# A change to a kernel

A Trainium2 kernel in Tile. Each change is traced through the code before it is run; then its result is given, and at the end why.

## The inputs

From the reference program:

~~~python
D_MODEL = 1024
BATCH = 1
SEQ = 256
DEPTH = 1
DA_HEADS = 8
DA_HEAD_DIM = 64
DA_V_DIM = 2 * DA_HEAD_DIM
DA_QK_W = DA_HEADS * 2 * DA_HEAD_DIM
DA_V_W = DA_HEADS * DA_V_DIM
Q_BLOCK = 128
DIL_PAIRS = ((128, 1), (512, 4), (2048, 16))
DIL_HEADS_PER_GROUP = 4
DIL_HEADS = DIL_HEADS_PER_GROUP * len(DIL_PAIRS)
DIL_HEAD_DIM = 64
DIL_W = DIL_HEADS * DIL_HEAD_DIM
DIL_OUT_W = DIL_HEADS_PER_GROUP * DIL_HEAD_DIM
N_BRANCH = 2
IN_COLS = 2 * DA_QK_W + DA_V_W + 3 * DIL_W + N_BRANCH * D_MODEL
ROPE_THETA = 500000.0
ROT_DIM = 16
D_FF = 2816
EPS = 1e-6
NEG = -1e30
N_META = 16
D_HY = 512
HY_GROUPS = 8
HY_SHORT = 3
HY_EMB = 33
HY_BANDS = (HY_EMB - 1) // 2
HY_FFN = 64
HY_TARGET = 1e-2
HY_DECAY_HI = 0.3
HY_DECAY_LO = 1.5
D_RG = 1024
RG_HEADS = 8
RG_HEAD_DIM = D_RG // RG_HEADS
RG_CONV = 4
RG_C = 8.0
PEER_HEADS = 8
N_KEYS = 128
N_EXPERTS = N_KEYS * N_KEYS
D_KEY = 256
D_HALF = D_KEY // 2
PEER_TOPK = 16
PEER_CHUNK = 16
D_IN = 3 * D_HY + 2 * D_RG + 2 * D_MODEL
def setup_inputs(seed=0):
    out = dict(first_inputs(seed))
    for name, value in second_inputs(seed + 1).items():
        if name != "x":
            out[name + "_2"] = value
    return out
def setup_inputs(seed=0):
    import zlib
    import numpy as np
    out = dict(_drawn_inputs(seed))
    spreads = {}
    factors = {'g_final_2': 8.287,
     'g_mix_2': 2.815,
     'b_gate_2': 7.675,
     'hy_conv_b_2': 2.895,
     'hy_b1_2': 2.889,
     'hy_freq_2': 8.0,
     'rg_gate_b_2': 27.47,
     'g_ffn_2': 30.728,
     'rg_conv_b_2': 6.03}
    for name, (base, spread) in spreads.items():
        noise = np.random.default_rng([zlib.crc32(name.encode()), seed]).standard_normal(out[name].shape)
        drawn = base * np.exp(spread * noise) if base else spread * noise
        out[name] = __import__('jax').numpy.asarray(drawn.astype(out[name].dtype))
    for name, factor in factors.items():
        out[name] = (out[name] * factor).astype(out[name].dtype)
    return out
~~~

## The kernel

This version passes the check below. Parts that the changes do not touch are left out, as marked.

~~~python
import math
from contextlib import ExitStack
from itertools import chain
import numpy as np
import concourse.bass as bass
from concourse import mybir
from concourse._compat import with_exitstack
F32 = mybir.dt.float32
F32R = mybir.dt.float32r
BF16 = mybir.dt.bfloat16
I32 = mybir.dt.int32
U32 = mybir.dt.uint32
AF = mybir.ActivationFunctionType
ALU = mybir.AluOpType
AX = mybir.AxisListType
PSUM = bass.MemoryType.PSUM
D = 1024
T = 256
META = 16
L = T + META
NFF = 22
EPS = 1e-6
NEG = -1e30
THETA = 500000.0
LAG = 4
SWAP = list(range(8, 16)) + list(range(8)) + list(range(16, 32))
HALVES = (slice(0, 512), slice(512, 1024))
FREE_ACC, FREE_MM = ("tr", "tr", "acc", "acc"), ("tr", "tr", "mm", "mm")
DA_SCALE = 0.125
LAM_INIT = 0.8 - 0.6 * math.exp(-0.3 * 0)
TC = ((0, 91), (91, 91), (182, 90))
NF = L + 1
FC = 91
RAW, NH, NL, AHEAD = 3, 4, 4, 4
MAGIC = 12582912.0
INV2PI = float(np.float32(1.0 / (2.0 * math.pi)))
TWO_PI = 2.0 * math.pi
PI_A = float(np.float32(6.28125))
PI_B = float(np.float32(TWO_PI - 6.28125))
PI_C = float(np.float32(TWO_PI - 6.28125 - float(np.float32(TWO_PI - 6.28125))))
PRE1, PREM, PRE2, MIX, FFN = range(5)
POST1, POSTM, POST2, FINAL = range(4)
def _col_blocks(w, nk, per):
    k, c = w.shape
    a = w.reshape(nk, 128, c // (128 * per), per, 128).transpose(2, 1, 3, 0, 4)
    return a.reshape(-1, 128, 1024)
def _row_blocks(w):
    return w.reshape(-1, 128, 1024)
def _ffn_stream(w_gu, w_down):
    gu = _col_blocks(w_gu, 8, 1)
    dn = _row_blocks(w_down)
    out = []
    for j in range(NFF):
        out += [gu[j], gu[NFF + j]]
        if j:
            out.append(dn[j - 1])
    out.append(dn[NFF - 1])
    return out
GATES_A = 2
MIX_ORDER = [(0, 0), (0, 1), (0, 2), (1, 0), (1, 1), (1, 2)]
def _stream(a):
# ... lines 62 to 71 left out
    gates = [w for c in range(8) for w in (gab[c], gbb[c])]
    for n, (s, g) in enumerate(MIX_ORDER):
        units += [qb[2 * g + s], kb[2 * g + s]]
        if n == 2:
# ... lines 76 to 93 left out
    v = np.concatenate([v[124:], v[:124]], axis=0)
    return units, np.ascontiguousarray(u), np.ascontiguousarray(v)
COLS = {}
def _columns(a):
    parts = []
    n = 0
    def put(name, x):
        nonlocal n
        COLS[name] = n
        n += x.shape[1]
        parts.append(x.astype(np.float32, copy=False))
    def chan(x):
        return np.ascontiguousarray(x.reshape(-1, 128).T)
    def pad(x):
        return np.concatenate([x, np.zeros((128 - x.shape[0], x.shape[1]), np.float32)], axis=0)
    p = np.arange(128)
    r = p % 64
# ... lines 111 to 126 left out
    put("mlp", pad(mlp))
    return np.concatenate(parts, axis=1)
def _constants():
    import ml_dtypes
# ... lines 131 to 145 left out
    tt = np.linspace(0.0, 1.0, L, dtype=np.float32)[:, None]
# ... lines 147 to 186 left out
class Stream:
    def __init__(self, nc, pool, srcs):
        self.nc, self.pool = nc, pool
        self.src = [s[i] for s in srcs for i in range(s.shape[0])]
        self.raw, self.out = {}, {}
        self.loaded = self.done = self.used = 0
        self.pool_every = 0
    def load_to(self, n):
        while self.loaded < min(n, len(self.src)):
            t = self.pool.tile([128, 1024], F32, tag="raw", name="raw", bufs=RAW)
            self.nc.sync.dma_start(t, self.src[self.loaded])
            self.raw[self.loaded] = t
            self.loaded += 1
    def split_to(self, n):
        nc = self.nc
        while self.done < min(n, len(self.src)):
            i = self.done
            self.load_to(i + 1)
            raw = self.raw.pop(i)
            h = self.pool.tile([128, 1024], F32R, tag="wh", name="wh", bufs=NH)
            lo = self.pool.tile([128, 1024], F32R, tag="wl", name="wl", bufs=NL)
            nc.scalar.copy(h, raw)
            eng = nc.gpsimd if self.pool_every and i % self.pool_every == 0 else nc.vector
            eng.tensor_tensor(lo, raw, h.bitcast(F32), op=ALU.subtract)
            self.out[i] = (h, lo)
            self.done += 1
            self.load_to(i + 1 + RAW)
    def next(self, ahead=AHEAD):
        i = self.used
        self.used += 1
        self.split_to(i + ahead)
        return self.out.pop(i)
class Pump:
    def __init__(self):
        self.active = []
    def add(self, gen):
        self.active.append(gen)
    def step(self):
        for g in list(self.active):
            try:
                next(g)
            except StopIteration:
                self.active.remove(g)
    def drain(self):
        while self.active:
            self.step()
@with_exitstack
def body(ctx, tc, a, o, upto=99):
    nc = tc.nc
    ctx.enter_context(tc.manual_schedule())
    P0 = ctx.enter_context(tc.tile_pool(name="p0", bufs=1))
    PS = ctx.enter_context(tc.tile_pool(name="ps", bufs=1, space=PSUM))
    ws = Stream(nc, P0, [a["ws"], a["us"], a["vs"]])
    pump = Pump()
    def psum(tag):
        return PS.tile([128, 512], F32, tag=tag, name=tag, bufs={"mm": 2, "acc": 3, "od": 1, "tr": 2}[tag])
    def accs():
        return [psum("acc"), psum("acc"), psum("acc"), psum("od")]
    def cols(name, i=0, n=1):
        k = COLS[name] + i
        return col_t[:, k:k + n]
    def mm3(out, lh, ll, rh, rl, start, stop):
        nc.tensor.matmul(out, lh, rh, start=start, stop=False)
        nc.tensor.matmul(out, lh, rl, start=False, stop=False)
        nc.tensor.matmul(out, ll, rh, start=False, stop=stop)
    def gemm_w(out, w, xs, nk=8, base=0):
        h, lo = w
        for n in range(nk):
            sl = slice((base + n) * 128, (base + n + 1) * 128)
            mm3(out, h[:, sl], lo[:, sl], xs[0][n], xs[1][n], n == 0, n == nk - 1)
    def gemm_rows(acc, w, xh, xl, start, stop):
        h, lo = w
        for tt in range(2):
            ts_ = slice(tt * 128, tt * 128 + 128)
            for hf in range(2):
                cs = slice(hf * 512, hf * 512 + 512)
                mm3(acc[2 * tt + hf], xh[:, ts_], xl[:, ts_], h[:, cs], lo[:, cs], start, stop)
    def split(h, lo, src, eng=None):
        nc.scalar.copy(h, src)
        (eng or nc.vector).tensor_tensor(lo, src, h.bitcast(F32), op=ALU.subtract)
    xctx = ctx.enter_context(ExitStack())
    PX = xctx.enter_context(tc.tile_pool(name="px", bufs=1))
    ident = P0.tile([128, 128], F32, name="ident")
    col_t = P0.tile([128, a["cols"].shape[1]], F32, name="col_t")
    nhalf = P0.tile([128, 16], F32, name="nhalf")
    hT = P0.tile([128, 8, L], F32R, tag="hT", name="hT")
    lT = P0.tile([128, 8, L], F32R, tag="lT", name="lT")
    x = PX.tile([128, 2, D], F32, name="x")
    nc.sync.dma_start(x[:, 0, :], a["x"][:128])
    nc.scalar.dma_start(x[:, 1, :], a["x"][128:])
    nc.gpsimd.dma_start(ident, a["ident"])
    nc.scalar.dma_start(col_t, a["cols"])
    ws.load_to(RAW)
    nc.gpsimd.memset(nhalf, -0.5)
    def gain(i, pool):
        g = pool.tile([128, D], F32, tag="gain", name="gain", bufs=1)
        nc.gpsimd.dma_start(g, a["gains"][i:i + 1, :].to_broadcast([128, D]))
        return g
    xs_all = ([hT[:, k, :] for k in range(8)], [lT[:, k, :] for k in range(8)])
    xs_x = ([hT[:, k, META:L] for k in range(8)], [lT[:, k, META:L] for k in range(8)])
    def inv_root(r, s, eps):
        p, n = r.shape
        nc.gpsimd.tensor_scalar(r, s, eps, None, op0=ALU.add)
        nc.gpsimd.tensor_tensor(r, r, nhalf[:p, :n], op=ALU.pow)
    def row_sum(pool, src, p=128):
        sq = pool.tile([128, D], F32, tag="junk", name="junk", bufs=1)
        r = pool.tile([128, 1], F32, tag="rstd", name="rstd", bufs=4)
        nc.scalar.activation(sq[:p], src, AF.Square, scale=1.0 / 32.0, accum_out=r[:p])
        return r[:p]
    def finish(acc, ops):
        for n, i in ((0, 0), (0, 1), (0, 2), (1, 0), (1, 1), (0, 3), (1, 2), (1, 3)):
            (h, lo), xh, xl = ops[n]
            ts_, cs = slice(i // 2 * 128, i // 2 * 128 + 128), slice(i % 2 * 512, i % 2 * 512 + 512)
            mm3(acc[i], xh[:, ts_], xl[:, ts_], h[:, cs], lo[:, cs], False, n == 1)
    def half_sums(pool, src, factor=1.0, junk=None):
        sq = pool.tile([128, D], F32, tag="junk", name="junk", bufs=1) if junk is None else junk
        ss = pool.tile([128, 2], F32, tag="ssq2", name="ssq2", bufs=2)
        for hf, sl in enumerate(HALVES):
            nc.scalar.activation(sq[:, sl], src(sl), AF.Square, scale=1.0 / (32.0 * factor), accum_out=ss[:, hf:hf + 1])
        return ss
    def rstd(pool, ss, factor=1.0):
        r = pool.tile([128, 1], F32, tag="rstd", name="rstd", bufs=4)
        nc.gpsimd.tensor_scalar(r, ss[:, 0:1], ss[:, 1:2], EPS / (factor * factor), op0=ALU.add, op1=ALU.add)
        nc.gpsimd.tensor_tensor(r, r, nhalf[:, :1], op=ALU.pow)
        return r
    def residual(pool, acc, g, factor):
        if g is None:
            for tt in range(2):
                for hf, sl in enumerate(HALVES):
                    nc.vector.tensor_tensor(x[:, tt, sl], acc[2 * tt + hf], x[:, tt, sl], op=ALU.add)
            return
        ss, ys = [], []
        for tt in range(2):
            ss.append(half_sums(pool, lambda sl: acc[2 * tt + sl.start // 512], factor))
            ys.append(pool.tile([128, D], F32, tag="xn", name="xn", bufs=2))
        for tt in range(2):
            for hf, sl in enumerate(HALVES):
                nc.vector.tensor_tensor(ys[tt][:, sl], acc[2 * tt + hf], g[:, sl], op=ALU.mult)
            r = rstd(pool, ss[tt], factor)
            for sl in HALVES:
                nc.vector.scalar_tensor_tensor(x[:, tt, sl], ys[tt][:, sl], r, x[:, tt, sl], op0=ALU.mult, op1=ALU.add)
    def norm_x(pool, gi, tags, early=lambda: None):
        ss = [half_sums(pool, lambda sl: x[:, tt, sl]) for tt in range(2)]
        pts = [psum(t) for t in tags]
        for tt in range(2):
            r = rstd(pool, ss[tt])
            y = pool.tile([128, D], F32, tag="xn", name="xn", bufs=2)
            for sl in HALVES:
                nc.vector.tensor_scalar(y[:, sl], x[:, tt, sl], r, None, op0=ALU.mult)
            for k in range(8):
                c = k // 4 * T + tt * 128
                nc.tensor.transpose(pts[k % 4][:, c:c + 128], y[:, k * 128:k * 128 + 128], ident)
        early()
        for k in range(8):
            c = k // 4 * T
            evac_norm(pts[k % 4][:, c:c + T], k, gi, META, T)
    def evac_norm(src, k, gi, c0, n):
        h, lo = hT[:, k, c0:c0 + n], lT[:, k, c0:c0 + n]
        g = cols("g_pre", gi * 8 + k)
        nc.scalar.activation(h, src, AF.Copy, scale=g)
        nc.vector.scalar_tensor_tensor(lo, src, g, h.bitcast(F32), op0=ALU.mult, op1=ALU.subtract)
    def norm_meta(pool, gi):
        meta = pool.tile([META, D], F32, name="meta")
# ... lines 350 to 352 left out
        yield
        inv_root(r, r, EPS)
        nc.vector.tensor_scalar(meta, meta, r, None, op0=ALU.mult)
        yield
        pt = psum("tr")
        for k in range(8):
            nc.tensor.transpose(pt[:, k * META:k * META + META], meta[:, k * 128:k * 128 + 128], ident[:META, :META])
        yield
        for k in range(8):
            evac_norm(pt[:, k * META:k * META + META], k, gi, 0, META)
            if k == 3:
                yield
    def ffn(pool, gpost, gi, tags):
        acc = accs()
        hs = {}
        def down(j):
            ah, al = hs.pop(j)
            gemm_rows(acc, ws.next(), ah, al, j == 0, j == NFF - 1)
        for j in range(NFF):
            pt = psum("mm")
            gemm_w(pt[:, :T], ws.next(), xs_x)
            gemm_w(pt[:, T:], ws.next(), xs_x)
            s = pool.tile([128, T], F32, tag="silu", name="silu", bufs=2)
            nc.scalar.activation(s, pt[:, :T], AF.Silu)
            av = pool.tile([128, T], F32, tag="av", name="av", bufs=2)
            nc.vector.tensor_tensor(av, s, pt[:, T:], op=ALU.mult)
            ah = pool.tile([128, T], F32R, tag="ah", name="ah", bufs=3)
            al = pool.tile([128, T], F32R, tag="al", name="al", bufs=3)
            split(ah, al, av)
            hs[j] = (ah, al)
            if 0 < j < NFF - 1:
                down(j - 1)
            pump.step()
        pump.drain()
        finish(acc, [(ws.next(AHEAD - n), *hs.pop(j)) for n, j in enumerate((NFF - 2, NFF - 1))])
        residual(pool, acc, gpost, 0.5)
        norm_x(pool, gi, tags)
    def dump():
        for tt in range(2):
            nc.sync.dma_start(o[tt * 128:(tt + 1) * 128, :], x[:, tt, :])
    def range_reduce(pool, out, arg, shift, shape):
        k = pool.tile(shape, F32, tag="rr_k", name="rr_k", bufs=1)
        nc.vector.tensor_scalar(k, arg, INV2PI, shift / TWO_PI, op0=ALU.mult, op1=ALU.add)
        nc.vector.tensor_scalar(k, k, MAGIC, None, op0=ALU.add)
        nc.vector.tensor_scalar(k, k, -MAGIC, None, op0=ALU.add)
        nc.vector.scalar_tensor_tensor(out, k, -PI_A, arg, op0=ALU.mult, op1=ALU.add)
        nc.vector.scalar_tensor_tensor(out, k, -PI_B, out, op0=ALU.mult, op1=ALU.add)
        nc.vector.scalar_tensor_tensor(out, k, -PI_C, out, op0=ALU.mult, op1=ALU.add)
        if shift:
            nc.vector.tensor_scalar(out, out, shift, None, op0=ALU.add)
        nc.vector.tensor_scalar(out, out, 3.1415925, -3.1415925, op0=ALU.min, op1=ALU.max)
    mctx = ctx.enter_context(ExitStack())
    MC = mctx.enter_context(tc.tile_pool(name="mc", bufs=1))
    identb = MC.tile([128, 128], BF16, name="identb")
    masks = MC.tile([128, 3, 2, T], BF16, name="masks")
    posi = MC.tile([128, T], I32, name="posi")
    ropeC = MC.tile([128, T], F32, name="ropeC")
    ropeS = MC.tile([128, T], F32, name="ropeS")
    ones = MC.tile([64, 128], F32, name="ones")
    lprod = MC.tile([64, 2], F32, name="lprod")
    lexp = MC.tile([128, 2], F32, name="lexp")
    nlam = MC.tile([128, 1], F32, name="nlam")
    def mixer_tables(FP):
        nc.gpsimd.dma_start(identb, a["identb"])
        nc.gpsimd.dma_start(masks, a["masks"])
        nc.gpsimd.dma_start(posi, a["pos"].to_broadcast([128, T]))
        ang = FP.tile([128, T], F32, name="ang")
        nc.vector.tensor_copy(ang, posi)
        nc.vector.tensor_scalar(ang, ang, cols("inv"), None, op0=ALU.mult)
        yield
        yield
        range_reduce(FP, ropeS, ang, 0.0, [128, T])
        yield
        range_reduce(FP, ropeC, ang, math.pi / 2, [128, T])
        nc.scalar.activation(ropeS, ropeS, AF.Sin)
        nc.scalar.activation(ropeC, ropeC, AF.Sin)
        nc.vector.tensor_scalar(ropeS, ropeS, cols("sign"), None, op0=ALU.mult)
        yield
        nc.gpsimd.memset(ones, 1.0)
        nc.gpsimd.tensor_tensor(lprod, cols("lam", 0, 2)[:64], cols("lam", 2, 2)[:64], op=ALU.mult)
        yield
        lps = psum("tr")
        nc.tensor.matmul(lps[:, :2], ones, lprod, start=True, stop=True)
        yield
        nc.scalar.activation(lexp, lps[:, :2], AF.Exp)
        nc.vector.tensor_tensor(nlam, lexp[:, 1:2], lexp[:, 0:1], op=ALU.subtract)
        nc.vector.tensor_scalar(nlam, nlam, -LAM_INIT, None, op0=ALU.add)
    def first_splits():
        ws.pool_every = 2
        ws.split_to(2)
        ws.pool_every = 0
    with tc.tile_pool(name="ffn1", bufs=1) as FP:
        norm_x(FP, PRE1, FREE_ACC, first_splits)
        pump.add(mixer_tables(FP))
        ffn(FP, gain(POST1, FP), PREM, FREE_MM)
    if upto == 1:
        return dump()
    with tc.tile_pool(name="mix", bufs=1) as MP:
        va = MP.tile([128, 2, D], F32, tag="va", name="va")
        ov = MP.tile([128, 2, 8, 128], F32, name="ov")
        oaH = MP.tile([128, 8, T], F32R, name="oaH")
        oaL = MP.tile([128, 8, T], F32R, name="oaL")
        vz = MP.tile([128, 2, 12, 128], F32, name="vz")
        kdiag = [MP.tile([128, 2, T], F32, name=f"kdiag{i}") for i in range(3)]
# ... lines 457 to 460 left out
        acc = accs()
        for k in range(8):
            gemm_rows(acc, ws.next(), hT[:, k, META:L], lT[:, k, META:L], k == 0, k == 7)
        for tt in range(2):
            for hf in range(2):
                sl = slice(hf * 512, hf * 512 + 512)
                if hf:
                    nc.scalar.copy(va[:, tt, sl], acc[2 * tt + hf])
                else:
                    nc.vector.tensor_copy(va[:, tt, sl], acc[2 * tt + hf])
        def qk_block(qk, i):
            pt = psum("mm")
            gemm_w(pt[:, :T], ws.next(), xs_x)
            nc.scalar.copy(qk[:, i, :], pt[:, :T])
        def qk_tile():
            return MP.tile([128, 2, T], F32, tag="qk", name="qk", bufs=3)
        def rope_pair(qk, res):
            sw = MP.tile([128, 2, T], F32, tag="sw", name="sw", bufs=2)
# ... lines 479 to 485 left out
            qr = MP.tile([128, T], F32, tag="qr", name="qr", bufs=2)
            nc.vector.tensor_tensor(qr, qk[:, 0], sw[:, 0], op=ALU.add)
            for c in range(2):
                ps_ = slice(c * 64, c * 64 + 64)
                nc.vector.tensor_tensor(kd[ps_, c, :], qk[ps_, 1], sw[ps_, 1], op=ALU.add)
            res.append((qr, kd))
            yield
        def scores(qr, kd, mask):
            out = []
            for qt in range(2):
                sc = psum("acc")
                if mask is not None:
                    nc.tensor.matmul(sc, identb, masks[:, mask, qt][:, None, :].to_broadcast([128, 2, T]),
                                     start=True, stop=False)
                nc.tensor.matmul(sc, qr[:, qt * 128:qt * 128 + 128], kd.rearrange("p a t -> p (a t)"),
                                 start=mask is None, stop=True)
                out.append(sc.rearrange("p (a t) -> p a t", a=2))
            return out
        def exps(sc, e, mx, nb, ls):
            for qt in range(2):
                nc.vector.tensor_reduce(mx[:, qt, :], sc[qt], axis=AX.X, op=ALU.max)
                nc.vector.tensor_scalar(nb[:, qt, :], mx[:, qt, :], -DA_SCALE, None, op0=ALU.mult)
                for c in range(2):
                    nc.scalar.activation(e[:, qt, c, :], sc[qt][:, c, :], AF.Exp, bias=nb[:, qt, c:c + 1],
                                         scale=DA_SCALE, accum_out=ls[:, qt, c:c + 1])
        def transpose4(src):
            pt = psum("tr")
            v = pt.rearrange("p (k q) -> p k q", k=2)
            for qt in range(2):
                for kc in range(2):
                    nc.tensor.transpose(v[:, kc, qt * 128:qt * 128 + 128],
                                        src[:, qt, kc * 128:kc * 128 + 128], ident)
            return v
        def diff_head(h, qk):
# ... lines 520 to 524 left out
            e = MP.tile([128, 2, 2, T], F32, tag="e", name="e", bufs=2)
            mx = MP.tile([128, 2, 2], F32, tag="mx", name="mx", bufs=2)
            nb = MP.tile([128, 2, 2], F32, tag="nb", name="nb", bufs=2)
            ls = MP.tile([128, 2, 2], F32, tag="ls", name="ls", bufs=2)
# ... lines 529 to 539 left out
            aT = MP.tile([128, 2, T], F32, tag="aT", name="aT", bufs=2)
# ... lines 541 to 552 left out
        def subln():
            while len(heads_done) < 8:
                yield
            sq = MP.tile([128, 2, 8, 128], F32, tag="big", name="sq", bufs=1)
            ss = MP.tile([128, 2, 8], F32, name="ss")
# ... lines 558 to 594 left out
        odH = MP.tile([128, 2, T], F32R, name="odH")
        odL = MP.tile([128, 2, T], F32R, name="odL")
        dl = {}
        def dil_scores(s, g, qk):
# ... lines 599 to 604 left out
            if g == 0:
                dl[s] = (MP.tile([128, 3, 2, 2, T], F32, tag="big2", name="ed", bufs=1),
                         MP.tile([128, 3, 2, 2], F32, tag="mxd", name="mxd", bufs=2),
                         MP.tile([128, 3, 2, 2], F32, tag="nbd", name="nbd", bufs=2),
                         MP.tile([128, 3, 2, 2], F32, tag="lsd", name="lsd", bufs=2))
# ... lines 610 to 614 left out
            m = MP.tile([128, 2, 2], F32, tag="md", name="md", bufs=2)
# ... lines 616 to 636 left out
            for n in range(8):
                if 1 <= n <= 6:
                    es[n - 1] = MP.tile([128, 2, T], F32, tag="eT", name="eT", bufs=2)
# ... lines 640 to 652 left out
        def gate_blocks(c0, c1):
            if not sg:
                sg.extend(MP.tile([128, 8, T], F32, tag=t, name=f"sg_{t}") for t in ("va", "big"))
            for c in range(c0, c1):
                for i in range(2):
                    pt = psum("mm")
                    gemm_w(pt[:, :T], ws.next(), xs_x)
                    if i:
                        nc.scalar.copy(sg[i][:, c, :], pt[:, :T])
                    else:
                        nc.vector.tensor_copy(sg[i][:, c, :], pt[:, :T])
                    pump.step()
        for n, (s, g) in enumerate(MIX_ORDER):
            qk = qk_tile()
            qk_block(qk, 0)
# ... lines 668 to 671 left out
            if n == 2:
                pump.add(subln())
                for gg in range(3):
                    pt = psum("mm")
                    for kh in range(2):
                        h, lo = ws.next()
                        for tt in range(2):
                            for k in range(4):
                                kk = 4 * kh + k
                                tsl = slice(META + tt * 128, META + tt * 128 + 128)
                                mm3(pt[:, tt * T:tt * T + T], hT[:, kk, tsl], lT[:, kk, tsl],
                                    h[:, k * 256:k * 256 + 256], lo[:, k * 256:k * 256 + 256],
                                    kk == 0 and tt == 0, kk == 7 and tt == 1)
                        pump.step()
                    for c in range(2):
# ... lines 687 to 704 left out
        def merge_out():
            c, m = merged.pop(0)
            split(hT[:, c:c + 2, META:L], lT[:, c:c + 2, META:L], m)
        for b in range(4):
# ... lines 709 to 714 left out
            m = MP.tile([128, 2, T], F32, tag="xn", name="mg", bufs=2)
            nc.vector.tensor_tensor(m, pt.rearrange("p (a t) -> p a t", a=2), sg[1][:, c:c + 2, :], op=ALU.mult)
            nc.gpsimd.tensor_tensor(m, m, sg[0][:, c:c + 2, :], op=ALU.add)
            merged.append((c, m))
            if b:
                merge_out()
        merge_out()
        acc = accs()
        g = gain(POSTM, MP)
        for k in range(6):
            gemm_rows(acc, ws.next(), hT[:, k, META:L], lT[:, k, META:L], k == 0, False)
        finish(acc, [(ws.next(AHEAD - n), hT[:, k, META:L], lT[:, k, META:L]) for n, k in enumerate((6, 7))])
        residual(MP, acc, g, 1.0)
        norm_x(MP, PRE2, FREE_ACC)
    mctx.close()
    if upto == 2:
        return dump()
    hctx = ctx.enter_context(ExitStack())
    PH = hctx.enter_context(tc.tile_pool(name="ph", bufs=1))
    dft = PH.tile([91, 2, 3, NF], F32, name="dft")
    idft = PH.tile([91, 2, 3, T], F32, name="idft")
    spec = PH.tile([91, 2, 3, 512], F32, name="spec")
    nc.gpsimd.dma_start(dft, a["dft"])
    nc.gpsimd.dma_start(idft, a["idft"])
    cdec = PH.tile([128, 16], F32, name="cdec")
    ncd = PH.tile([128, 16], F32, name="ncd")
# ... lines 741 to 753 left out
    def filt(HP):
        decay = HP.tile([91, 3, 512], F32, name="decay")
        zT = HP.tile([33, L], F32, name="zT")
        w1 = HP.tile([33, 64], F32, name="w1")
        w2 = HP.tile([64, 64], F32, name="w2")
        w3 = HP.tile([65, 1024], F32, name="w3")
        skip = HP.tile([1, 512], F32, name="skip")
        for t, n in ((decay, "decay"), (zT, "zT"), (w1, "hy_w1"), (w2, "hy_w2"), (w3, "hy_w3"), (skip, "skip")):
            nc.gpsimd.dma_start(t, a[n])
        hd = HP.tile([65, L], F32, name="hd")
        hr = HP.tile([64, L], F32, name="hr")
        nc.gpsimd.memset(hd, 1.0)
        yield
        for n, (w, src) in enumerate(((w1, zT), (w2, hd[:64]))):
            pt = psum("tr")
            nc.tensor.matmul(pt[:64, :L], w, src, start=True, stop=True)
            yield
            nc.vector.tensor_scalar(hr, pt[:64, :L], cols("mlp", 2 * n)[:64], cols("mlp", 2 * n + 1)[:64],
                                    op0=ALU.add, op1=ALU.mult)
            ha = HP.tile([64, L], F32, tag="ha", name="ha", bufs=1)
# ... lines 774 to 776 left out
        ks = HP.tile([91, 3, 512], F32, name="ks")
        kd = HP.tile([91, 3, 512], F32, name="kd")
        kf = HP.tile([91, 512], F32, name="kf")
        kb = HP.tile([91, 512], F32, name="kb")
        for i, (t0, n) in enumerate(TC):
            pts = []
            for j in range(2):
                pt = psum("tr")
                nc.tensor.matmul(pt[:n], hd[:, t0:t0 + n], w3[:, j * 512:j * 512 + 512], start=True, stop=True)
                pts.append(pt)
            yield
            nc.vector.tensor_tensor(kf[:n], pts[0][:n], decay[:n, i], op=ALU.mult)
            nc.vector.tensor_tensor(kb[:n], pts[1][:n], decay[:n, i], op=ALU.mult)
            if i == 0:
                nc.vector.tensor_copy(kb[0:1], skip)
            nc.gpsimd.tensor_tensor(ks[:n, i], kf[:n], kb[:n], op=ALU.add)
            nc.gpsimd.tensor_tensor(kd[:n, i], kb[:n], kf[:n], op=ALU.subtract)
            yield
        for part, src in ((0, ks), (1, kd)):
            for f in range(3):
                pt = psum("tr")
                for i, (t0, n) in enumerate(TC):
                    nc.tensor.matmul(pt[:FC], dft[:n, part, i, f * FC:(f + 1) * FC], src[:n, i],
                                     start=i == 0, stop=i == 2)
                yield
                nc.scalar.copy(spec[:, part, f], pt[:FC])
                yield
    with tc.tile_pool(name="ffn2", bufs=1) as FP:
# ... lines 805 to 808 left out
    with tc.tile_pool(name="b2", bufs=1) as BP:
        rxp = BP.tile([128, 8, L + 6], F32, tag="rxp", name="rxp")
        nc.gpsimd.memset(rxp, 0.0)
        xc = [BP.tile([128, 8, L], F32, name=f"xc{d}") for d in range(2)]
        rr = BP.tile([128, 8, L], F32, tag="rr", name="rr")
        ii = BP.tile([128, 8, L], F32, tag="ii", name="ii")
        aa = BP.tile([128, 8, L], F32, name="aa")
        got = {"rx": 0, "conv": 0, "hy": 0, "sig": False}
        def rg_taps(b, first):
            for d in range(2):
                out = xc[d][:, b, :]
                for j in ((0,) if first else (1, 2, 3)):
                    off = 3 - j if d == 0 else 3 + j
                    src = rxp[:, b, off:off + L]
                    w = cols("rg_w", (d * 4 + j) * 8 + b)
                    if first:
                        nc.gpsimd.tensor_scalar(out, src, w, cols("rg_b", d * 8 + b), op0=ALU.mult, op1=ALU.add)
                    else:
                        nc.vector.scalar_tensor_tensor(out, src, w, out, op0=ALU.mult, op1=ALU.add)
        def rg_conv():
            for b in range(9):
                while got["rx"] <= min(b, 7):
                    yield
                if b:
                    rg_taps(b - 1, False)
                    got["conv"] = b
                if b < 8:
                    rg_taps(b, True)
                yield
        def gate_load(d):
            gate_w = BP.tile([128, 16, 128], F32, tag="gate_w", name="gate_w")
            nc.scalar.dma_start(gate_w, a["gate_w"][:, d * 16:d * 16 + 16, :])
            return gate_w
        def gate_mm(d, gate_w, b):
            pts = []
            for g in range(2):
                pt = psum("od" if b % 2 and g else "acc")
                nc.tensor.matmul(pt[:, :L], gate_w[:, g * 8 + b, :], xc[d][:, b, :], start=True, stop=True)
                pts.append(pt)
            return pts
        def gate_out(d, pts, b):
            for g, dst in ((0, rr), (1, ii)):
                nc.scalar.activation(dst[:, b, :], pts[g][:, :L], AF.Sigmoid,
                                     bias=cols("gate_b", (d * 2 + g) * 8 + b))
        def rg_gates(d, gate_w):
            for b in range(8):
                while got["conv"] < min(b + 3, 8):
                    yield
                pts = gate_mm(d, gate_w, b)
                yield
                gate_out(d, pts, b)
# ... lines 860 to 877 left out
        def rg_scan(d, b):
            nc.vector.tensor_tensor(rr[:, b, :], rr[:, b, :], xc[d][:, b, :], op=ALU.mult)
            if d == 0:
                nc.vector.tensor_tensor_scan(xc[d][:, b, :], aa[:, b, :], rr[:, b, :], 0.0, op0=ALU.mult, op1=ALU.add)
            else:
                nc.vector.tensor_tensor_scan(xc[d][:, b, ::-1], aa[:, b, ::-1], rr[:, b, ::-1], 0.0,
                                             op0=ALU.mult, op1=ALU.add)
                nc.gpsimd.tensor_tensor(xc[0][:, b, META:], xc[0][:, b, META:], xc[1][:, b, META:], op=ALU.add)
        glg = []
        late = []
        def gate_sigmoid(b):
            t = glg[b // 8][:, b % 8, :]
            nc.scalar.activation(t, t, AF.Sigmoid, bias=cols("b_gate", b))
# ... lines 891 to 923 left out
        hyp = BP.tile([128, L + 2], F32, name="hyp0"), BP.tile([128, L + 2], F32, name="hyp1")
        for t in hyp:
            nc.gpsimd.memset(t, 0.0)
        hu = BP.tile([128, 12, L], F32, tag="hu", name="hu")
        vt = BP.tile([91, 3, 512], F32, name="vt")
        hyH = BP.tile([128, 4, T], F32R, tag="meta", name="hyH")
        hyL = BP.tile([128, 4, T], F32R, tag="gain", name="hyL")
        def hyena():
# ... lines 932 to 938 left out
            for f in range(3):
# ... lines 940 to 947 left out
                us = BP.tile([91, 2, 512], F32, tag="junk", name="us", bufs=1)
                tmp = BP.tile([91, 2, 512], F32, tag="xn", name="tmp", bufs=2)
# ... lines 950 to 970 left out
        for n in range(12):
# ... lines 972 to 977 left out
            for j in range(3):
                w = cols("hy_w", j * 12 + blk)
                if j == 0:
                    nc.vector.tensor_scalar(out, t[:, 0:L], w, cols("hy_b", blk), op0=ALU.mult, op1=ALU.add)
                else:
                    nc.vector.scalar_tensor_tensor(out, t[:, j:j + L], w, out, op0=ALU.mult, op1=ALU.add)
            if 4 <= n < 8:
# ... lines 985 to 988 left out
        for b in range(16):
            if b % 8 == 0:
                glg.append(BP.tile([128, 8, T], F32, tag="rxp" if b else "glg", name=f"glg{b // 8}"))
            pt = psum("mm")
            gemm_w(pt[:, :T], ws.next(), xs_x)
            if got["sig"]:
                nc.scalar.activation(glg[b // 8][:, b % 8, :], pt[:, :T], AF.Sigmoid, bias=cols("b_gate", b))
            else:
                nc.scalar.copy(glg[b // 8][:, b % 8, :], pt[:, :T])
                late.append(b)
            pump.step()
        while got["hy"] < 4:
            pump.step()
        ws.pool_every = 0
        while late[:1] and late[0] < 8:
            gate_sigmoid(late.pop(0))
        hxs = ([hyH[:, k, :] for k in range(4)], [hyL[:, k, :] for k in range(4)])
        th = BP.tile([128, 8, T], F32, tag="hu", name="th")
        def hy_out(i):
            pt = psum("mm")
            w = ws.next()
            for j in range(2):
                gemm_w(pt[:, j * T:j * T + T], w, hxs, nk=4, base=4 * j)
            nc.vector.tensor_tensor(th[:, 2 * i:2 * i + 2, :], pt.rearrange("p (a t) -> p a t", a=2),
                                    glg[0][:, 2 * i:2 * i + 2, :], op=ALU.mult)
# ... lines 1014 to 1020 left out
        yrH = BP.tile([128, 8, T], F32R, tag="rr", name="yrH")
        yrL = BP.tile([128, 8, T], F32R, tag="ii", name="yrL")
        for b in range(8):
            pt = psum("mm")
            gemm_w(pt[:, :T], ws.next(), xs_x)
            y = BP.tile([128, T], F32, tag="mg", name="yg", bufs=2)
# ... lines 1027 to 1031 left out
        def merge_out():
            c, m = merged.pop(0)
            split(hT[:, c, META:L], lT[:, c, META:L], m)
        rxs = ([yrH[:, k, :] for k in range(8)], [yrL[:, k, :] for k in range(8)])
        for c in range(8):
            pt = psum("mm")
            gemm_w(pt[:, :T], ws.next(), rxs)
            m = BP.tile([128, T], F32, tag="mg", name="mg", bufs=2)
            nc.vector.tensor_tensor(m, pt[:, :T], glg[1][:, c, :], op=ALU.mult)
            nc.gpsimd.tensor_tensor(m, m, th[:, c, :], op=ALU.add)
            merged.append((c, m))
            if c:
                merge_out()
        merge_out()
        acc = accs()
        for k in range(6):
            gemm_rows(acc, ws.next(), hT[:, k, META:L], lT[:, k, META:L], k == 0, False)
        finish(acc, [(ws.next(AHEAD - n), hT[:, k, META:L], lT[:, k, META:L]) for n, k in enumerate((6, 7))])
        residual(BP, acc, None, 1.0)
        norm_x(BP, FFN, FREE_ACC)
    hctx.close()
    if upto == 4:
        return dump()
    res = nc.dram_tensor("res", (T, D), F32, kind="Internal").ap()
    for tt in range(2):
        nc.sync.dma_start(res[tt * 128:(tt + 1) * 128, :], x[:, tt, :])
    xctx.close()
    PP = ctx.enter_context(tc.tile_pool(name="peer", bufs=1))
    DP = ctx.enter_context(tc.tile_pool(name="dp", bufs=1, space=bass.MemoryType.DRAM))
    iota = PP.tile([128, 128], F32, name="iota")
    nc.gpsimd.dma_start(iota, a["iota"])
    eT = [PP.tile([128, 3, 128], F32, name=f"eT{tt}") for tt in range(2)]
    stored = [DP.tile([128, 8 if i < 15 else 4, T], F32, name=f"act{i}") for i in range(16)]
    def experts_in(i, between=pump.step):
        pt = psum("mm")
        gemm_w(pt[:, :T], ws.next(), xs_x)
        between()
        gemm_w(pt[:, T:], ws.next(), xs_x)
        st = PP.tile([128, 2, T], F32, tag="st", name="st", bufs=2)
        last[i] = st
        nc.scalar.activation(st, pt.rearrange("p (e t) -> p e t", e=2), AF.Gelu_apprx_tanh)
        if i < 62:
            nc.scalar.dma_start(stored[i // 4][:, 2 * (i % 4):2 * (i % 4) + 2, :], st)
    last = {}
    n_in = [0]
    with tc.tile_pool(name="route", bufs=1) as RP:
        keys = RP.tile([128, 16, 128], F32, name="keys")
        nc.gpsimd.dma_start(keys, a["keys"])
        v = RP.tile([128, 2, 16, 16], F32, name="v")
        vi = RP.tile([128, 2, 16, 16], U32, name="vi")
        def top16(val, idx, src, n):
            scr = RP.tile([128, 256], F32, tag="scr", name="scr", bufs=1)
            nc.vector.max(val[:, 0:8], src)
            nc.vector.max_index(idx[:, 0:8], val[:, 0:8], src)
            nc.vector.match_replace(scr[:, :n], val[:, 0:8], src, -3.0e38)
            nc.vector.max(val[:, 8:16], scr[:, :n])
            nc.vector.max_index(idx[:, 8:16], val[:, 8:16], scr[:, :n])
        def key_scores(b, qb):
            pt = psum("acc")
            for tt in range(2):
                nc.tensor.matmul(pt[:, tt * 128:tt * 128 + 128], qb[:, tt * 128:tt * 128 + 128], keys[:, b, :],
                                 start=True, stop=True)
            yield
            for tt in range(2):
                top16(v[:, tt, b], vi[:, tt, b], pt[:, tt * 128:tt * 128 + 128], 128)
        ws.pool_every = 2
        for b in range(16):
            pt = psum("mm")
            gemm_w(pt[:, :T], ws.next(), xs_x)
            qb = RP.tile([128, T], F32, tag="qb", name="qb", bufs=2)
# ... lines 1102 to 1104 left out
        def route(tt):
            B4 = [128, 8, 16, 16]
            vf = RP.tile([128, 16, 16], F32, tag="vf", name="vf", bufs=1)
            nc.vector.tensor_copy(vf, vi[:, tt])
            cand = RP.tile([128, 8, 256], F32, tag="cand", name="cand")
# ... lines 1110 to 1114 left out
            cs = RP.tile([128, 8, 16], F32, tag="cs", name="cs", bufs=1)
            ci = RP.tile([128, 8, 16], U32, tag="ci", name="ci", bufs=1)
# ... lines 1117 to 1121 left out
            ee = RP.tile([128, 3, 8, 16], F32, tag="ee", name="ee", bufs=1)
            ex = RP.tile([128, 8, 16], F32, tag="ex", name="ex", bufs=1)
            nc.vector.tensor_tensor(ex, cs, cs[:, :, 0:1].to_broadcast([128, 8, 16]), op=ALU.subtract)
            nc.scalar.activation(ex, ex, AF.Exp)
            pos = RP.tile([128, 2, 8, 16], F32, tag="pos", name="pos", bufs=1)
            cf = RP.tile([128, 8, 16], F32, tag="cf", name="cf", bufs=1)
# ... lines 1128 to 1132 left out
            sm = RP.tile([128, 8], F32, tag="sm", name="sm", bufs=1)
# ... lines 1134 to 1137 left out
            for p in range(2):
                oh = RP.tile([128, 8, 16, 16], F32, tag="oh", name="oh")
# ... lines 1140 to 1152 left out
        def route_all():
            yield
            for tt in range(2):
                yield from route(tt)
# ... lines 1157 to 1162 left out
    with tc.tile_pool(name="dense", bufs=1) as GP:
        gd = GP.tile([128, 128, T], F32, name="gd")
        wp = GP.tile([128, 2, 128], F32R, name="wp")
        def weights_dense():
            ohs = {}
            for t in range(T + LAG):
                if t < T:
# ... lines 1170 to 1172 left out
                    o1 = GP.tile([128, 128], F32R, tag="oh1", name="oh1", bufs=5)
                    oh = GP.tile([128, 2, 128], F32R, tag="ow", name="oh2", bufs=6)
# ... lines 1175 to 1181 left out
                if u >= 0:
                    if u % 2 == 0:
                        pt = psum("acc")
                    o1, oh = ohs.pop(u)
                    nc.tensor.matmul(pt[:, u % 2 * T:u % 2 * T + T], o1, oh.rearrange("p n e -> p (n e)"),
                                     start=True, stop=True)
                    if u % 2 == 1:
                        v = pt.rearrange("p (t n e) -> p n e t", t=2, n=2)
# ... lines 1190 to 1198 left out
        def paced(i):
            for _ in range(min(i + 1, busy) * total // busy - min(i, busy) * total // busy):
                pump.step()
        sv = {}
        def fetch(b):
            if b < 16:
                sv[b] = P0.tile([128, 8, T], F32, tag="lT" if b % 2 else "hT", name="sv")
                nc.gpsimd.dma_start(sv[b][:, :8 if b < 15 else 4, :], stored[b])
        order = list(range(124, 128)) + list(range(124))
        def act_split(n):
            e = order[n]
            src = last[e // 2] if e >= 124 else sv[e // 8][:, e % 8 - e % 2:e % 8 - e % 2 + 2, :]
            if e % 2 == 0:
                nc.gpsimd.tensor_tensor(src, src, gd[:, e:e + 2, :], op=ALU.mult)
            ah = GP.tile([128, T], F32R, tag="ow", name="ah", bufs=6)
            al = GP.tile([128, T], F32R, tag="ow", name="al", bufs=6)
            split(ah, al, src[:, e % 2])
            if e % 8 == 7 and e < 120:
                fetch(e // 8 + 2)
            return ah, al
        for i in range(left // 2):
            experts_in(n_in[0] + i, lambda: paced(2 * i))
            paced(2 * i + 1)
            if i == left // 2 - 2:
# ... lines 1223 to 1227 left out
        acc = accs()
        for n in range(126):
            nxt.append(act_split(n + 2))
            ah, al = nxt.pop(0)
            gemm_rows(acc, ws.next(), ah, al, n == 0, False)
        gf = P0.tile([128, D], F32, tag="raw", name="gf", bufs=RAW)
        nc.scalar.dma_start(gf, a["gains"][FINAL:FINAL + 1, :].to_broadcast([128, D]))
        x2 = [P0.tile([128, D], F32, tag="raw", name="x2", bufs=RAW) for tt in range(2)]
        for tt in range(2):
            nc.scalar.dma_start(x2[tt], res[tt * 128:(tt + 1) * 128, :])
        finish(acc, [(ws.next(), *nxt[n]) for n in range(2)])
        for tt in range(2):
            for hf, sl in enumerate(HALVES):
                nc.vector.tensor_tensor(x2[tt][:, sl], acc[2 * tt + hf], x2[tt][:, sl], op=ALU.add)
        jk = P0.tile([128, D], F32, tag="wh", name="jk", bufs=NH)
        ss = [half_sums(GP, lambda sl: x2[tt][:, sl], junk=jk) for tt in range(2)]
        for tt in range(2):
            r = rstd(GP, ss[tt])
            for hf, sl in enumerate(HALVES):
                nc.vector.scalar_tensor_tensor(x2[tt][:, sl], x2[tt][:, sl], r, gf[:, sl], op0=ALU.mult, op1=ALU.mult)
                eng = nc.scalar if hf else nc.sync
                eng.dma_start(o[tt * 128:(tt + 1) * 128, sl], x2[tt][:, sl])
def kernel(**inputs):
    import concourse.bacc as _bacc
# ... lines 1252 to 1256 left out
    for name, v in data.items():
        arrays[f"in_{name}_dram"] = v
        args[name] = nc.dram_tensor(f"in_{name}_dram", v.shape, mybir.dt.from_np(v.dtype), kind="ExternalInput").ap()
    out = nc.dram_tensor("out_0_dram", (T, D), F32, kind="ExternalOutput").ap()
    with _tile.TileContext(nc) as tc:
        body(tc, args, out)
    r = _run(nc, [arrays], core_ids=[0])
    return np.asarray(r.results[0]["out_0_dram"]).reshape(1, T, D)
~~~

## The check

Each version is built for the chip and then run in the instruction-level simulator with its race detector on. The run must end, and the outputs must be finite and agree with the reference within bounds. A version can fail by a data race, a semaphore race, a deadlock, NaN or inf, wrong values, a read of memory that it has not written, or a refusal by the build. The simulator fills memory that was never written with NaN and refuses most reads of bytes that still belong to an earlier tile. Tile gives a tile its slot at its first write; tiles of one tag take their slots in the order in which the code first writes them, while other ready work may be reordered; a deadlock over slots is found when the kernel is built.

## Change 1, to the kernel above

~~~diff
--- before.py
+++ after.py
@@ -52,9 +52,9 @@
     out = []
     for j in range(NFF):
         out += [gu[j], gu[NFF + j]]
-        if j:
+        if 0 < j < NFF - 2:
             out.append(dn[j - 1])
-    out.append(dn[NFF - 1])
+    out += dn[NFF - 3], dn[NFF - 2], dn[NFF - 1]
     return out
 GATES_A = 2
 MIX_ORDER = [(0, 0), (0, 1), (0, 2), (1, 0), (1, 1), (1, 2)]
@@ -278,6 +278,7 @@
     nc.scalar.dma_start(col_t, a["cols"])
     ws.load_to(RAW)
     nc.gpsimd.memset(nhalf, -0.5)
+    root_t = P0.tile([128, 1], F32, name="root_t")
     def gain(i, pool):
         g = pool.tile([128, D], F32, tag="gain", name="gain", bufs=1)
         nc.gpsimd.dma_start(g, a["gains"][i:i + 1, :].to_broadcast([128, D]))
@@ -294,48 +295,64 @@
         nc.scalar.activation(sq[:p], src, AF.Square, scale=1.0 / 32.0, accum_out=r[:p])
         return r[:p]
     def finish(acc, ops):
-        for n, i in ((0, 0), (0, 1), (0, 2), (1, 0), (1, 1), (0, 3), (1, 2), (1, 3)):
+        for n, i in ((0, 0), (0, 1), (1, 0), (1, 1), (0, 2), (0, 3), (1, 2), (1, 3)):
             (h, lo), xh, xl = ops[n]
             ts_, cs = slice(i // 2 * 128, i // 2 * 128 + 128), slice(i % 2 * 512, i % 2 * 512 + 512)
             mm3(acc[i], xh[:, ts_], xl[:, ts_], h[:, cs], lo[:, cs], False, n == 1)
-    def half_sums(pool, src, factor=1.0, junk=None):
-        sq = pool.tile([128, D], F32, tag="junk", name="junk", bufs=1) if junk is None else junk
-        ss = pool.tile([128, 2], F32, tag="ssq2", name="ssq2", bufs=2)
-        for hf, sl in enumerate(HALVES):
-            nc.scalar.activation(sq[:, sl], src(sl), AF.Square, scale=1.0 / (32.0 * factor), accum_out=ss[:, hf:hf + 1])
-        return ss
-    def rstd(pool, ss, factor=1.0):
-        r = pool.tile([128, 1], F32, tag="rstd", name="rstd", bufs=4)
-        nc.gpsimd.tensor_scalar(r, ss[:, 0:1], ss[:, 1:2], EPS / (factor * factor), op0=ALU.add, op1=ALU.add)
-        nc.gpsimd.tensor_tensor(r, r, nhalf[:, :1], op=ALU.pow)
-        return r
-    def residual(pool, acc, g, factor):
-        if g is None:
-            for tt in range(2):
+    class RowNorm:
+        def __init__(self, pool, src, junk, factor=1.0):
+            self.src, self.sq = src, junk
+            self.k, self.eps = 1.0 / (32.0 * factor), EPS / (factor * factor)
+            self.ss = pool.tile([128, 2], F32, tag="ssq2", name="ssq2", bufs=4)
+            self.r = pool.tile([128, 1], F32, tag="rstd", name="rstd", bufs=4)
+        def half(self, hf):
+            nc.scalar.activation(self.sq, self.src(hf), AF.Square, scale=self.k, accum_out=self.ss[:, hf:hf + 1])
+            if hf == 0:
+                nc.gpsimd.tensor_scalar(self.ss[:, :1], self.ss[:, :1], self.eps, None, op0=ALU.add)
+        def root(self):
+            nc.scalar.activation(self.r, self.ss[:, 1:2], AF.Sqrt, bias=self.ss[:, :1])
+            nc.vector.reciprocal(self.r, self.r)
+            return self.r
+        def root_pool(self):
+            nc.gpsimd.tensor_tensor(self.r, self.ss[:, :1], self.ss[:, 1:2], op=ALU.add)
+            nc.gpsimd.tensor_tensor(self.r, self.r, nhalf[:, :1], op=ALU.pow)
+            return self.r
+    def warm_root():
+        nc.scalar.activation(root_t, nhalf[:, :1], AF.Sqrt, scale=-2.0)
+    def close(pool, acc, g, factor, gi, tags, early=lambda: None):
+        pts = [psum(t) for t in tags]
+        jk = pool.tile([128, 512], F32, tag="junk", name="junk", bufs=1)
+        nx = [RowNorm(pool, lambda hf, tt=tt: x[:, tt, HALVES[hf]], jk) for tt in range(2)]
+        ny = g is not None and [RowNorm(pool, lambda hf, tt=tt: acc[2 * tt + hf], jk, factor) for tt in range(2)]
+        def update(tt):
+            if g is not None:
+                ny[tt].half(0)
+                ny[tt].half(1)
+                y = pool.tile([128, D], F32, tag="xn", name="xn", bufs=2)
                 for hf, sl in enumerate(HALVES):
-                    nc.vector.tensor_tensor(x[:, tt, sl], acc[2 * tt + hf], x[:, tt, sl], op=ALU.add)
-            return
-        ss, ys = [], []
-        for tt in range(2):
-            ss.append(half_sums(pool, lambda sl: acc[2 * tt + sl.start // 512], factor))
-            ys.append(pool.tile([128, D], F32, tag="xn", name="xn", bufs=2))
-        for tt in range(2):
-            for hf, sl in enumerate(HALVES):
-                nc.vector.tensor_tensor(ys[tt][:, sl], acc[2 * tt + hf], g[:, sl], op=ALU.mult)
-            r = rstd(pool, ss[tt], factor)
-            for sl in HALVES:
-                nc.vector.scalar_tensor_tensor(x[:, tt, sl], ys[tt][:, sl], r, x[:, tt, sl], op0=ALU.mult, op1=ALU.add)
-    def norm_x(pool, gi, tags, early=lambda: None):
-        ss = [half_sums(pool, lambda sl: x[:, tt, sl]) for tt in range(2)]
-        pts = [psum(t) for t in tags]
-        for tt in range(2):
-            r = rstd(pool, ss[tt])
-            y = pool.tile([128, D], F32, tag="xn", name="xn", bufs=2)
-            for sl in HALVES:
-                nc.vector.tensor_scalar(y[:, sl], x[:, tt, sl], r, None, op0=ALU.mult)
+                    nc.vector.tensor_tensor(y[:, sl], acc[2 * tt + hf], g[:, sl], op=ALU.mult)
+                r = ny[tt].root()
+            if acc is not None:
+                for hf, sl in enumerate(HALVES):
+                    if g is None:
+                        nc.vector.tensor_tensor(x[:, tt, sl], acc[2 * tt + hf], x[:, tt, sl], op=ALU.add)
+                    else:
+                        nc.vector.scalar_tensor_tensor(x[:, tt, sl], y[:, sl], r, x[:, tt, sl], op0=ALU.mult,
+                                                       op1=ALU.add)
+        def turn(tt, r, eng):
+            dg = pool.tile([128, 128], F32, tag="diag", name="diag", bufs=2)
+            eng.tensor_scalar(dg, ident, r, None, op0=ALU.mult)
             for k in range(8):
                 c = k // 4 * T + tt * 128
-                nc.tensor.transpose(pts[k % 4][:, c:c + 128], y[:, k * 128:k * 128 + 128], ident)
+                nc.tensor.matmul(pts[k % 4][:, c:c + 128], x[:, tt, k * 128:k * 128 + 128], dg, start=True, stop=True)
+        update(0)
+        nx[0].half(0)
+        update(1)
+        nx[0].half(1)
+        turn(0, nx[0].root_pool(), nc.gpsimd)
+        nx[1].half(0)
+        nx[1].half(1)
+        turn(1, nx[1].root(), nc.vector)
         early()
         for k in range(8):
             c = k // 4 * T
@@ -380,13 +397,14 @@
             al = pool.tile([128, T], F32R, tag="al", name="al", bufs=3)
             split(ah, al, av)
             hs[j] = (ah, al)
-            if 0 < j < NFF - 1:
+            if 0 < j < NFF - 2:
                 down(j - 1)
             pump.step()
         pump.drain()
+        warm_root()
+        down(NFF - 3)
         finish(acc, [(ws.next(AHEAD - n), *hs.pop(j)) for n, j in enumerate((NFF - 2, NFF - 1))])
-        residual(pool, acc, gpost, 0.5)
-        norm_x(pool, gi, tags)
+        close(pool, acc, gpost, 0.5, gi, tags)
     def dump():
         for tt in range(2):
             nc.sync.dma_start(o[tt * 128:(tt + 1) * 128, :], x[:, tt, :])
@@ -442,7 +460,8 @@
         ws.split_to(2)
         ws.pool_every = 0
     with tc.tile_pool(name="ffn1", bufs=1) as FP:
-        norm_x(FP, PRE1, FREE_ACC, first_splits)
+        warm_root()
+        close(FP, None, None, 1.0, PRE1, FREE_ACC, first_splits)
         pump.add(mixer_tables(FP))
         ffn(FP, gain(POST1, FP), PREM, FREE_MM)
     if upto == 1:
@@ -721,11 +740,11 @@
         merge_out()
         acc = accs()
         g = gain(POSTM, MP)
+        warm_root()
         for k in range(6):
             gemm_rows(acc, ws.next(), hT[:, k, META:L], lT[:, k, META:L], k == 0, False)
         finish(acc, [(ws.next(AHEAD - n), hT[:, k, META:L], lT[:, k, META:L]) for n, k in enumerate((6, 7))])
-        residual(MP, acc, g, 1.0)
-        norm_x(MP, PRE2, FREE_ACC)
+        close(MP, acc, g, 1.0, PRE2, FREE_ACC)
     mctx.close()
     if upto == 2:
         return dump()
@@ -1044,11 +1063,11 @@
                 merge_out()
         merge_out()
         acc = accs()
+        warm_root()
         for k in range(6):
             gemm_rows(acc, ws.next(), hT[:, k, META:L], lT[:, k, META:L], k == 0, False)
         finish(acc, [(ws.next(AHEAD - n), hT[:, k, META:L], lT[:, k, META:L]) for n, k in enumerate((6, 7))])
-        residual(BP, acc, None, 1.0)
-        norm_x(BP, FFN, FREE_ACC)
+        close(BP, acc, None, 1.0, FFN, FREE_ACC)
     hctx.close()
     if upto == 4:
         return dump()
@@ -1235,14 +1254,17 @@
         x2 = [P0.tile([128, D], F32, tag="raw", name="x2", bufs=RAW) for tt in range(2)]
         for tt in range(2):
             nc.scalar.dma_start(x2[tt], res[tt * 128:(tt + 1) * 128, :])
+        warm_root()
         finish(acc, [(ws.next(), *nxt[n]) for n in range(2)])
         for tt in range(2):
             for hf, sl in enumerate(HALVES):
                 nc.vector.tensor_tensor(x2[tt][:, sl], acc[2 * tt + hf], x2[tt][:, sl], op=ALU.add)
-        jk = P0.tile([128, D], F32, tag="wh", name="jk", bufs=NH)
-        ss = [half_sums(GP, lambda sl: x2[tt][:, sl], junk=jk) for tt in range(2)]
+        jk = P0.tile([128, 1024], F32, tag="wh", name="jk", bufs=NH)
         for tt in range(2):
-            r = rstd(GP, ss[tt])
+            fn = RowNorm(GP, lambda hf: x2[tt][:, HALVES[hf]], jk[:, :512])
+            fn.half(0)
+            fn.half(1)
+            r = fn.root()
             for hf, sl in enumerate(HALVES):
                 nc.vector.scalar_tensor_tensor(x2[tt][:, sl], x2[tt][:, sl], r, gf[:, sl], op0=ALU.mult, op1=ALU.mult)
                 eng = nc.scalar if hf else nc.sync
~~~

### Trace

1. Hunks in order.
- `_ffn_stream`: `dn[NFF-3]` moves behind the last gate/up pair.
- New `root_t` [128,1] in `P0`.
- `finish`: new order of (n, i) pairs over `acc[0..3]`.
- `half_sums`, `rstd`, `residual`, `norm_x` become `RowNorm`, `warm_root`, `close`. `junk` is [128,512], `ssq2` has bufs 4, new tag `diag` [128,128] bufs 2, matmuls against `dg` replace the transposes into `pts`.
- `ffn`: `down(NFF - 3)` leaves the loop; tags `ah`, `al` (bufs 3).
- Four call sites use `close`, with `warm_root` before them.
- Final norm: `RowNorm` per `tt` with `jk[:, :512]`.

2. Do stream and consumer agree? NFF = 22. The stream gives gu0, gu22; then for j = 1..19 gu[j], gu[22+j], dn[j-1]; j = 20 and 21 give gate/up only; the tail is dn19, dn20, dn21. The consumer calls `down(j - 1)` for j = 1..19, which is dn0..dn18, then `down(19)`, then `finish` takes two units for j = 20, 21. Both sides count 44 + 19 + 3 = 66 units. `down(19)` has start False and stop False, and `down(0)` still opens the groups.

3. Do three `ah` slots suffice? At j = 19 `down(18)` frees hs18, so hs19 stays live. j = 20 writes hs20 into the slot of hs17, and j = 21 writes hs21 into the slot of hs18, whose last reader was issued at j = 19. Three tiles are live in three slots, and no write waits on a later instruction. For `wh`/`wl` (4 slots), `ws.next()` in `down(19)` at index i splits to i+3. `ws.next(AHEAD)` at i+1 splits unit i+4 into the slot of unit i, whose matmuls are already issued. `ws.next(AHEAD - 1)` at i+2 splits nothing more.

4. `finish` order: for each i the pair (0,i) precedes (1,i): i = 0 at places 1 and 3, i = 1 at 2 and 4, i = 2 at 5 and 7, i = 3 at 6 and 8. `stop` sits on n == 1, the last write of each bank. In the final call both units come from `ws.next()` at the end of the stream, where `min(n, len(self.src))` caps the split.

5. `RowNorm` arithmetic. `Square` with scale 1/(32·factor) sums to mean(src²)/factor² over both halves, since 32² = 1024. `half(0)` adds eps/factor² to `ss[:, :1]` on GpSimd, in SBUF. `root` computes Sqrt(ss1 + ss0), then the VectorE reciprocal, giving factor/sqrt(mean + eps), the value of the old `rstd`. The Trainium skill, "ScalarE: Activation LUTs", warns that Sqrt has a loose error budget and reports 58 ULP at most on [1,2), about 7e-6 relative. That is a small precision loss and not a certain failure. `warm_root` takes Sqrt(-2 × -0.5) = 1 from `nhalf`, which the memset wrote earlier; `root_t` is only written.

6. Slots of `rstd` and `ssq2` in `close`. With `g` given there are four `RowNorm` objects. First writes of `ss` come in the order ny0, nx0, ny1, nx1, and of `r` in the order ny0, ny1, nx0, nx1: four tiles in four slots each. One more `rstd` user is `row_sum` in `norm_meta`, whose call lines are left out. A fifth tile would wait only for readers of an earlier tile, already issued. `xn` takes two tiles per `close` in two slots.

7. Is `x` read at the right time? `update(0)` writes both halves of `x[:, 0]`, then `nx[0].half(0)` reads the first. `update(1)` writes `x[:, 1]` before `nx[1].half`. With `acc is None` and `g is None`, `update` does nothing and `ny` is False and never indexed. With `g is None` and `acc` given, only the add runs. The lambdas bind `tt=tt`; in the final block the lambda is used within its own trip. `jk` is written by ScalarE alone and never read.

8. `turn`: `matmul(out, x[:, tt, k*128:...], dg)` gives out[d, t'] = sum over t of x[t, d]·dg[t, t'] = x[t', d]·r[t'], the transposed normalised row. Both operands are F32 in SBUF, 128×128, and the output is 128 fp32 columns inside one bank. `eng.tensor_scalar(dg, ident, r, ...)` on GpSimd has SBUF operands only, all from partition 0. Columns: tt = 0 writes 0:128 (k < 4) and 256:384 (k ≥ 4), tt = 1 writes 128:256 and 384:512. Each has `start=True, stop=True`. The Trainium skill, "PSUM — Partial Sum Buffer", states that such a matmul clears bits and leaves data, so earlier blocks survive, and `evac_norm` reads 0:256 and 256:512, all written. An fp32 matmul multiplies where the transpose only moved data; each output has a single nonzero term.

9. PSUM slots for `pts`. `pts` is now declared at the top of `close`, but a slot is taken at the first write, in `turn(0)`. With FREE_ACC: `acc` holds three `acc` slots and `od`; `pts[2]` and `pts[3]` need the slots of `acc[0]` and `acc[1]`, read last in `update(0)`. `update(1)` reads `acc[2]`, `acc[3]` and is also issued before `turn(0)`. All matmuls of `finish` precede `turn` on the TensorE queue, so no cycle forms. With FREE_MM the `mm` tiles were last read at j = 20, 21, and `tr` users ended at `pump.drain()`. After the first `close`, the `accs()` in `ffn` take one free slot and two held by `pts`, released by `evac_norm`, issued earlier.

10. Same-bank access by two engines. `ny[tt].half` (ScalarE) and the `tensor_tensor` with `g` (VectorE) read the same `acc` tile; both are tracked accesses to one Tile tile, which Tile serialises per bank. The same holds for ScalarE and VectorE in `evac_norm`. The removed blocks held no explicit waits. `ss[:, :1]` passes ScalarE, GpSimd, ScalarE as tracked write and read pairs.

11. Space. `diag` adds 2 × 512 = 1024 bytes per pool, `ssq2` and `root_t` a few padded bytes. `junk` shrinks from 4096 to 2048 bytes where no other tile has the tag. In `BP` the tile `us` keeps it at 4096, and `row_sum` does so where it is called, so those pools grow by about 1 KiB. `xn` stays in `MP` and `BP` through `mg`, `y` and `tmp`. The totals are not formed here. The final `jk` keeps shape [128,1024] under `wh`.

12. Left out: lines 805 to 808 hold the `ffn2` calls; the signature of `ffn` is unchanged. Whether any omitted line names `rstd`, `half_sums` or `norm_x` cannot be seen.

13. Weighing. No certain fault was found. The possible ones, in order met: a refusal for SBUF space in `b2` from the 1 KiB of `diag`, then a precision miss from Sqrt or the fp32 diagonal matmul. The riskiest new access is the write of `turn(0)` into `pts[2]`, `pts[3]` in the slots of `acc[0]`, `acc[1]`; the line `update(0)`, issued before `turn(0, ...)`, holds their last readers and closes it. The forecast is that the version passes.

Verdict before the run: it passes the check (chance of passing: 77 in 100).

### Result

The version passed the check.

## Why change 1 passed

A near version deadlocked:

~~~text
DeadlockException: Deadlock detected!
Tile raw_2228 (needed by I-2229, InstDMACopy from kernel.py::197) is waiting for a slot of tag 'raw' (without tag= or offset=, a tile's tag is its name) of pool 'p0' (bufs=3); all of that tag's slots are held by raw_2039, raw_2078, raw_2096.
Tile junk_2135 (needed by I-2150, InstActivation from kernel.py::309) is waiting for a slot of tag 'junk' (without tag= or offset=, a tile's tag is its name) of pool 'ffn1' (bufs=1); all of that tag's slots are held by junk_2126.
If the tiles on a line above must be live at the same time, raise bufs= for their tag or give some of them another tag.
  line 1282, in kernel: with _tile.TileContext(nc) as tc:
~~~

From that version to this one:

~~~diff
--- before.py
+++ after.py
@@ -301,7 +301,7 @@
             mm3(acc[i], xh[:, ts_], xl[:, ts_], h[:, cs], lo[:, cs], False, n == 1)
     class RowNorm:
-        def __init__(self, pool, src, factor=1.0, junk=None):
-            self.src, self.k, self.eps = src, 1.0 / (32.0 * factor), EPS / (factor * factor)
-            self.sq = pool.tile([128, 512], F32, tag="junk", name="junk", bufs=1) if junk is None else junk
+        def __init__(self, pool, src, junk, factor=1.0):
+            self.src, self.sq = src, junk
+            self.k, self.eps = 1.0 / (32.0 * factor), EPS / (factor * factor)
             self.ss = pool.tile([128, 2], F32, tag="ssq2", name="ssq2", bufs=4)
             self.r = pool.tile([128, 1], F32, tag="rstd", name="rstd", bufs=4)
@@ -322,6 +322,7 @@
     def close(pool, acc, g, factor, gi, tags, early=lambda: None):
         pts = [psum(t) for t in tags]
-        nx = [RowNorm(pool, lambda hf, tt=tt: x[:, tt, HALVES[hf]]) for tt in range(2)]
-        ny = g is not None and [RowNorm(pool, lambda hf, tt=tt: acc[2 * tt + hf], factor) for tt in range(2)]
+        jk = pool.tile([128, 512], F32, tag="junk", name="junk", bufs=1)
+        nx = [RowNorm(pool, lambda hf, tt=tt: x[:, tt, HALVES[hf]], jk) for tt in range(2)]
+        ny = g is not None and [RowNorm(pool, lambda hf, tt=tt: acc[2 * tt + hf], jk, factor) for tt in range(2)]
         def update(tt):
             if g is not None:
@@ -1261,5 +1262,5 @@
         jk = P0.tile([128, 1024], F32, tag="wh", name="jk", bufs=NH)
         for tt in range(2):
-            fn = RowNorm(GP, lambda hf: x2[tt][:, HALVES[hf]], 1.0, jk[:, :512])
+            fn = RowNorm(GP, lambda hf: x2[tt][:, HALVES[hf]], jk[:, :512])
             fn.half(0)
             fn.half(1)
~~~

The tightest place was the tag `junk`, which has `bufs=1`. `close` interleaves its norms: `update(0)`, `nx[0].half(0)`, `update(1)`, `nx[0].half(1)`. In the near version each `RowNorm` made its own `junk` tile. With a gain given, `nx[0].half(0)` takes the one slot, and `ny[1].half(0)` inside `update(1)` needs it next. The holder is released only after `nx[0].half(1)`, which the code issues later on the same engine, ScalarE, under `tc.manual_schedule()`.

The message shows this shape: `junk_2135`, needed by the activation I-2150, waits in pool `ffn1` for the slot held by `junk_2126`. These are likely the tiles of `ny[1]` and `nx[0]`; the message does not name the objects. The wait on `raw` is likely a consequence, since `nc.scalar.copy(h, raw)` queues on that same ScalarE.

The rule comes from the check and the message: tiles that are live together need as many slots of their tag. This version keeps it with `jk = pool.tile([128, 512], F32, tag="junk", name="junk", bufs=1)`, one tile handed to all four `RowNorm` objects, so one slot suffices. The kernel before the change also had `bufs=1`, but `half_sums` wrote both halves of its tile back to back before the next tile was made. The chip is not run; the simulator pass settles nothing about it.

The trace in hindsight. The forecast was right, but no step closed the nearest risk. Step 6 counted slots for `ssq2`, `rstd` and `xn` and skipped `junk`. Of `jk`, step 7 noted only that ScalarE alone writes it and that it is never read, never asking whether one slot serves the interleaved norms; sharing `jk` is what answers it. Step 13 ranked the `pts` slots riskiest instead. The 66 units of step 2 (44 + 19 + 3) and the slot counts of steps 3 and 6 recount correctly. Steps 6 and 12 rested on left-out lines. The result settles the doubts on SBUF space, on omitted uses of the removed names, and on Sqrt and diagonal-matmul precision in the simulator.

To carry over. When a change interleaves the steps of several helper objects on one engine, list every tag they allocate, write-only scratch included, and count the tiles live at once against `bufs`. A tile holds its slot until its last access, even when nothing reads it.
